# A change to a kernel

A Trainium2 kernel in Tile. Each change is traced through the code before it is run; then its result is given, and at the end why.

## The inputs

From the reference program:

~~~python
D_MODEL = 1024
BATCH = 1
SEQ = 1024
DEPTH = 1
HEAD_DIM = 64
NSA_HEADS = 8
NSA_KV = 2
NSA_REP = NSA_HEADS // NSA_KV
RWKV_HEADS = 8
NSA_WIDTH = NSA_HEADS * HEAD_DIM
RWKV_WIDTH = RWKV_HEADS * HEAD_DIM
MIX_WIDTH = NSA_WIDTH + RWKV_WIDTH
KV_WIDTH = NSA_KV * HEAD_DIM
ROPE_DIM = HEAD_DIM // 4
ROPE_THETA = 500000.0
CMP_BLOCK = 32
CMP_STRIDE = 16
CMP_HIDDEN = 256
SEL_BLOCK = 64
SEL_TOPK = 8
WINDOW = 512
Q_BLOCK = 128
DECAY_RANK = 64
ICLR_RANK = 64
RWKV_SHIFT_WIDTH = 3 * RWKV_WIDTH + DECAY_RANK + ICLR_RANK
IN_SIZES = (NSA_WIDTH, KV_WIDTH, KV_WIDTH, KV_WIDTH, KV_WIDTH, KV_WIDTH, KV_WIDTH,
            3 * NSA_HEADS, NSA_WIDTH, RWKV_SHIFT_WIDTH, RWKV_WIDTH)
IN_WIDTH = sum(IN_SIZES)
SCALE = HEAD_DIM ** -0.5
RMS_EPS = 1e-6
GN_EPS = 64e-5
NEG_INF = -1e30
FORCE_BONUS = 1e3
kernel_name = "hymba_nsa_rwkv7_hybrid"
_drawn_inputs = setup_inputs
def setup_inputs(seed: int = 0) -> dict:
    key = jax.random.key(seed)
    ks = jax.random.split(key, 24)
    f32 = jnp.float32
    def nrm(k, shape, scale):
        return jax.random.normal(k, shape, f32) * scale
    L = DEPTH
    return {
        "x": nrm(ks[0], (BATCH, SEQ, D_MODEL), 1.0),
        "norm_g": 1.0 + nrm(ks[1], (L, D_MODEL), 0.05),
        "w_in": nrm(ks[2], (L, D_MODEL, IN_WIDTH), D_MODEL ** -0.5),
        "cmp_pos_k": nrm(ks[3], (L, CMP_BLOCK, HEAD_DIM), 0.1),
        "cmp_w1_k": nrm(ks[4], (L, CMP_BLOCK * HEAD_DIM, CMP_HIDDEN), (CMP_BLOCK * HEAD_DIM) ** -0.5),
        "cmp_w2_k": nrm(ks[5], (L, CMP_HIDDEN, HEAD_DIM), CMP_HIDDEN ** -0.5),
        "cmp_pos_v": nrm(ks[6], (L, CMP_BLOCK, HEAD_DIM), 0.1),
        "cmp_w1_v": nrm(ks[7], (L, CMP_BLOCK * HEAD_DIM, CMP_HIDDEN), (CMP_BLOCK * HEAD_DIM) ** -0.5),
        "cmp_w2_v": nrm(ks[8], (L, CMP_HIDDEN, HEAD_DIM), CMP_HIDDEN ** -0.5),
        "shift_mu": jax.random.uniform(ks[9], (L, RWKV_SHIFT_WIDTH), f32),
        "decay_w0": jax.random.uniform(ks[10], (L, RWKV_WIDTH), f32, -4.0, 1.0),
        "decay_up": nrm(ks[11], (L, DECAY_RANK, RWKV_WIDTH), 0.1 * DECAY_RANK ** -0.5),
        "iclr_a0": nrm(ks[12], (L, RWKV_WIDTH), 0.5),
        "iclr_up": nrm(ks[13], (L, ICLR_RANK, RWKV_WIDTH), 0.5 * ICLR_RANK ** -0.5),
        "k_k": 0.85 + nrm(ks[14], (L, RWKV_WIDTH), 0.05),
        "k_a": 1.0 + nrm(ks[15], (L, RWKV_WIDTH), 0.05),
        "r_k": nrm(ks[16], (L, RWKV_WIDTH), 0.1),
        "gn_w": 1.0 + nrm(ks[17], (L, RWKV_WIDTH), 0.05),
        "gn_b": nrm(ks[18], (L, RWKV_WIDTH), 0.02),
        "w_out": nrm(ks[19], (L, MIX_WIDTH, D_MODEL), MIX_WIDTH ** -0.5),
        "final_g": 1.0 + nrm(ks[20], (D_MODEL,), 0.05),
    }
def setup_inputs(seed=0):
    import zlib
    import numpy as np
    out = dict(_drawn_inputs(seed))
    spreads = {}
    factors = {'cmp_pos_k': 8.0,
     'cmp_w1_k': 3.713,
     'cmp_w2_k': 3.753,
     'cmp_pos_v': 6.011,
     'decay_up': 8.0,
     'k_k': 6.378,
     'k_a': 2.952,
     'gn_w': 3.099,
     'gn_b': 7.681}
    for name, (base, spread) in spreads.items():
        noise = np.random.default_rng([zlib.crc32(name.encode()), seed]).standard_normal(out[name].shape)
        drawn = base * np.exp(spread * noise) if base else spread * noise
        out[name] = __import__('jax').numpy.asarray(drawn.astype(out[name].dtype))
    for name, factor in factors.items():
        out[name] = (out[name] * factor).astype(out[name].dtype)
    return out
~~~

## The kernel

This version passes the check below. Parts that the changes do not touch are left out, as marked.

~~~python
import math
from contextlib import ExitStack
import numpy as np
import concourse.bass as bass
import concourse.tile as tile
from concourse import mybir
from concourse.masks import make_identity
FT = mybir.dt.float32
FR = mybir.dt.float32r
BF = mybir.dt.bfloat16
I32 = mybir.dt.int32
AF = mybir.ActivationFunctionType
OP = mybir.AluOpType
AX = mybir.AxisListType
PSUM = bass.MemoryType.PSUM
DRAM = bass.MemoryType.DRAM
S = 1024
D = 1024
NEG = -1e30
C_Q, C_KC, C_VC, C_KS, C_VS, C_KW, C_VW, C_GL, C_GN, C_R = (
    0, 512, 640, 768, 896, 1024, 1152, 1280, 1304, 1816)
C_K, C_V, C_WD, C_GR = 2328, 2840, 3352, 3480
DECAY = math.exp(-0.5)
def shape_constants():
# ... lines 25 to 27 left out
    half = 8
# ... lines 29 to 34 left out
    pair = np.tile(pair, (2, 1)).astype(f32)
    tri = np.where(p[None, :] > p[:, None], f32(NEG), f32(0))
    edge = np.where(p[None, :] <= p[:, None], f32(NEG), f32(0))
# ... lines 38 to 61 left out
M_PAIR, M_ONES, M_CEN, M_LANE, M_END = 0, 128, 256, 384, 640
L_CM, L_IMP, L_END = 512, 1024, 1097
def trunk_kernel(ctx, tc, x, norm_g, w_in, cmp_pos_k, cmp_w1_k, cmp_w2_k, cmp_pos_v, cmp_w1_v,
# ... lines 65 to 67 left out
    V, A, G, T = nc.vector, nc.scalar, nc.gpsimd, nc.tensor
    def plain(a):
        return a.bitcast(FT) if a.dtype == FR else a
    def dma(o, i):
        return nc.sync.dma_start(plain(o), plain(i))
    def show(name, ap):
        if dbg and name in dbg:
            dma(dbg[name], ap)
    def pool(stack, name, side=None, space=None, bufs=1):
        kw = dict(name=name, bufs=bufs, reuse_waits="tile")
        if side:
            kw["side"] = side
        if space:
            kw["space"] = space
        return stack.enter_context(tc.tile_pool(**kw))
    const = ctx.enter_context(tc.tile_pool(name="const", bufs=1, side="left"))
    small = ctx.enter_context(tc.tile_pool(name="small", bufs=2, side="left"))
    dram = ctx.enter_context(tc.tile_pool(name="dram", bufs=1, space=DRAM))
# ... lines 86 to 88 left out
    def psJ(name="pj"):
        return jps.tile([128, 512], FT, tag="J", name=name, bufs=2)
    def st(dt=FT, name="st"):
        return pj.tile([128, 512], dt, tag="st", name=name, bufs=3)
    def mm(o, l, r, start=True, stop=True):
        return T.matmul(o, l, r, start=start, stop=stop)
    ident = const.tile([128, 128], FT, name="ident")
    make_identity(nc, ident)
    mi = pj.tile([128, M_LANE - M_ONES], FT, name="mi")
    ones2 = mi[:, 0:128]
    center = mi[:, 128:256]
    pair01 = pj.tile([128, 128], BF, name="pair01")
    rst = pj.tile([128, 512], BF, name="rst")
    G.memset(rst, 1.0)
    G.memset(rst.rearrange("p (c t) -> p c t", t=64)[:, :, 0:1], 0.0)
    cols = const.tile([128, 80], FT, name="cols")
    NP = 73
# ... lines 106 to 119 left out
    dv = const.tile([128, 13 + 4 * 4], FT, name="dv")
    def prepare_constants(prow):
        p = psJ("pcol")
        T.transpose(p[:, :NP], prow[:NP, :], ident[:NP, :NP])
        V.tensor_copy(cols[:, :NP], p[:, :NP])
        V.tensor_scalar(dv[:, 0:13], cols[:, 0:13], -1.0, 1.0, op0=OP.mult, op1=OP.add)
        V.tensor_scalar(dv[:, 13:21], cols[:, 13:21], 0.5, None, op0=OP.mult)
        V.tensor_scalar(dv[:, 21:25], cols[:, 25:29], -0.5, 1.0, op0=OP.mult, op1=OP.add)
        V.tensor_scalar(dv[:, 25:29], cols[:, 25:29], 0.5, None, op0=OP.mult)
    def mu(i):
        return cols[:, i:i + 1]
    def omm(i):
        return dv[:, i:i + 1]
    def hw0(f):
        return dv[:, 13 + f:14 + f]
    def ha0(f):
        return dv[:, 17 + f:18 + f]
    def kkc(f):
        return cols[:, 21 + f:22 + f]
    def ka1(f):
        return dv[:, 21 + f:22 + f]
    def ka2(f):
        return dv[:, 25 + f:26 + f]
    def rkc(f):
        return cols[:, 29 + f:30 + f]
    def gnw(f):
        return cols[:, 33 + f:34 + f]
    def gnb(f):
        return cols[:, 37 + f:38 + f]
    def rsqrt(pool, v, n, tag, wide=None):
        ii = pool.tile([128, n], I32, tag=tag + "i", name=tag + "i")
        y = pool.tile([128, n], FT, tag=tag + "y", name=tag + "y")
        a = pool.tile([128, n], FT, tag=tag + "a", name=tag + "a")
        V.tensor_scalar(ii, v.bitcast(I32), 1, None, op0=OP.arith_shift_right)
        if n == 1:
            hv = pool.tile([128, 1], FT, tag=tag + "h", name=tag + "h")
# ... lines 156 to 170 left out
    dQ = dram.tile([512, S], FT, name="dQ")
    dU = dram.tile([128, 3, 512], FR, name="dU")
    dQH = dram.tile([512, S], FR, name="dQH")
    dQL = dram.tile([512, S], FR, name="dQL")
    dKH = [dram.tile([128, S], FR, name=f"dKH{b}") for b in range(2)]
    dKL = [dram.tile([128, S], FR, name=f"dKL{b}") for b in range(2)]
    dKC = [dram.tile([128, S], FT, name=f"dKC{b}") for b in range(2)]
    dKF = [dram.tile([128, S], FT, name=f"dKF{b}") for b in range(2)]
    dV = dram.tile([2, S, 128], FT, name="dV")
    dSG = dram.tile([4, 128, S], FT, name="dSG")
    dS = [dram.tile([128, 512], FT, name=f"dS{n}") for n in range(8)]
    dY = dram.tile([4, 128, S], FT, name="dY")
    dSR = dram.tile([4, 128, S], FT, name="dSR")
    hh = [pj.tile([128, 8, 512], FR, name=f"hh{i}") for i in range(2)]
    hl = [pj.tile([128, 8, 512], FR, name=f"hl{i}") for i in range(2)]
    wv = w_in.rearrange("l (k p) c -> p (l k) c", p=128)
    gt = const.tile([128, 8, 24], FT, name="gt")
    def start_stage():
        sp = pool(start_stack, "start", "right")
        sps = pool(start_stack, "startps", "right", PSUM)
        gb = sp.tile([128, D], FT, name="gb")
        xr = x.rearrange("b (n p) d -> (b n) p d", p=128)
        xts = [sp.tile([128, D], FT, name=f"x{t}") for t in range(8)]
# ... lines 194 to 198 left out
        for q in range(4):
            dma(xts[q + 1], xr[q + 1])
            raw = sp.tile([128, 2, 280], FT, name=f"vr{q}")
# ... lines 202 to 206 left out
        prow = sp.tile([80, 128], FT, name="prow")
        ups = [sp.tile([128, 512], FT, name=f"up{i}") for i in range(2)]
        pair = sp.tile([128, 128], FT, name="pair")
        load_constants(prow, ups, pair)
        for raw in raws:
            h_ = sp.tile([128, 2, 280], FR, tag="vh", name="vh", bufs=4)
            l_ = sp.tile([128, 2, 280], FR, tag="vl", name="vl", bufs=4)
# ... lines 214 to 218 left out
        for t in range(8):
            xt = xts[t]
            h = sp.tile([128, D], FT, tag="h", name="h", bufs=3)
            ss = small.tile([128, 2], FT, tag="ss", name="ss", bufs=3)
            vv = small.tile([128, 1], FT, tag="vv", name="vv", bufs=3)
# ... lines 224 to 233 left out
            p = sps.tile([128, 1024], FT, tag="ht", name="ht", bufs=2)
# ... lines 235 to 255 left out
        V.tensor_scalar(gt, gt, 0.5, 0.5, op0=OP.mult, op1=OP.add)
        up = sp.tile([128, 3, 512], FR, name="up")
# ... lines 258 to 262 left out
    def load_w(pieces, name, q):
        ks = slice(4 * q, 4 * q + 4)
        raw = pj.tile([128, 4, 128], FT, tag="wr", name=name + "r", bufs=1)
        for src, n, dst in pieces:
            dma(raw[:, :, dst:dst + n], wv[:, ks, src:src + n])
        wh = pj.tile([128, 4, 128], FR, tag="wh", name=name + "h", bufs=3)
        wl = pj.tile([128, 4, 128], FR, tag="wl", name=name + "l", bufs=3)
        A.activation(wh, raw, AF.Copy)
        V.tensor_tensor(wl, raw, wh.bitcast(FT), op=OP.subtract)
        return wh, wl
    class Group:
        def __init__(self, name, pieces, use):
            self.name, self.pieces, self.use, self.w = name, pieces, use, []
        def load(self, n):
            while len(self.w) < n:
                self.w.append(load_w(self.pieces, self.name, len(self.w)))
        def run(self):
            for half in range(2):
                p = psJ("p_" + self.name)
                for k in range(8):
                    wh, wl = (t[:, k % 4, :] for t in self.w[k // 4])
                    a, b = hh[half][:, k, :], hl[half][:, k, :]
                    mm(p, wh, a, start=(k == 0), stop=False)
                    yield
                    mm(p, wl, a, start=False, stop=False)
                    yield
                    mm(p, wh, b, start=False, stop=(k == 7))
                    if k == 7:
                        self.use(p, half)
                    yield
    class Filler:
        def __init__(self, groups):
            self.groups, self.at, self.gen = groups, -1, None
        def step(self, n):
# ... lines 297 to 310 left out
        def through(self, name):
            last = [g.name for g in self.groups].index(name)
            while self.at < last or (self.at == last and self.gen is not None):
                self.step(1)
    def shifted(i, outs):
        last = []
        def use(p, half):
            mt = pj.tile([128, 513], FT, tag="mt", name="mt", bufs=1)
            if half == 0:
                G.memset(mt[:, 0:1], 0.0)
            else:
                G.tensor_copy(mt[:, 0:1], last[0])
            A.activation(mt[:, 1:513], p, AF.Copy, scale=mu(i))
            if half == 0:
                last.append(small.tile([128, 1], FT, tag="last", name="last"))
                G.tensor_copy(last[0], mt[:, 512:513])
            V.scalar_tensor_tensor(outs[half], p, omm(i), mt[:, 0:512], op0=OP.mult, op1=OP.add)
        return use
    wS = pj.tile([128, S], FR, name="wS")
    aS = pj.tile([128, S], FR, name="aS")
    up_f = {}
    state = [None]
    HP = [slice(0, 64), slice(64, 128)]
    OP_ = [slice(64, 128), slice(0, 64)]
    def r2(name, bufs, shape=(128, 512), dt=FT):
        return rw.tile(list(shape), dt, tag=name, name=name, bufs=bufs)
    def e2(name, bufs, shape=(128, 512)):
        return re.tile(list(shape), FT, tag=name, name=name, bufs=bufs)
    def s2t():
        return e2("s2", 5)
    def psb1(tag, bufs=1):
        return lambda name: rps.tile([128, 512], FT, tag=tag, name=name, bufs=bufs)
    psE, psB, psN, psC, psY = psb1("E"), psb1("B", 2), psb1("N"), psb1("C"), psb1("Y")
    def v3(t, n=64):
        return t.rearrange("p (c t) -> p c t", t=n)
    def wkv_elementwise(n):
# ... lines 347 to 350 left out
        if hf == 0:
            up_f[f] = rw.tile([128, 3, 128], FR, tag="up", name="up", bufs=2)
# ... lines 353 to 358 left out
        A.activation(cum, p, AF.Tanh, bias=hw0(f), scale=0.5)
        G.tensor_scalar(cum, cum, -0.5 * DECAY, -0.5 * DECAY, op0=OP.mult, op1=OP.add)
        V.tensor_tensor_scan(cum, rst, cum, 0.0, op0=OP.mult, op1=OP.add)
        P = s2t()
        A.activation(P, cum, AF.Exp)
        iP = s2t()
        A.activation(iP, cum, AF.Exp, scale=-1.0)
# ... lines 366 to 370 left out
        A.activation(th, p, AF.Tanh, bias=ha0(f), scale=0.5)
        sq = s2t()
        A.activation(sq, k, AF.Square, scale=kkc(f))
# ... lines 374 to 377 left out
        ss = small.tile([128, 8], FT, tag="kss", name="kss")
# ... lines 379 to 386 left out
        V.scalar_tensor_tensor(kkn, k, kkc(f), pn, op0=OP.mult, op1=OP.mult)
# ... lines 388 to 393 left out
        V.scalar_tensor_tensor(kkn, th, 1.0, kkn, op0=OP.add, op1=OP.mult)
        V.scalar_tensor_tensor(bk[:, :, 0, :], kk3, 0.5, iP3, op0=OP.mult, op1=OP.mult)
        V.tensor_scalar(th, th, ka2(f), ka1(f), op0=OP.mult, op1=OP.add)
        G.tensor_tensor(th, th, k, op=OP.mult)
# ... lines 398 to 401 left out
        V.scalar_tensor_tensor(rk, r, rkc(f), th, op0=OP.mult, op1=OP.mult)
# ... lines 403 to 406 left out
        V.tensor_tensor(sv, p, v, op=OP.mult)
        dma(dS[n], sv)
        PC = small.tile([128, 8], FT, tag="PC", name="PC", bufs=4)
# ... lines 410 to 412 left out
    def wkv_products(n):
# ... lines 414 to 417 left out
        dA = dram.tile([2, 2, 8, 32, 32], FT, tag="dA", name="dA", bufs=2)
        dT = dram.tile([2, 2, 8, 32, 32], FT, tag="dT", name="dT", bufs=2)
# ... lines 420 to 506 left out
    def wkv_chain(n):
# ... lines 508 to 514 left out
        py = psY("py")
        for c in range(8):
            pc = psC("pc")
            o = slice(c * 64, c * 64 + 64)
            z = small.tile([128, 64], FT, tag="z", name="z", bufs=1)
            s0 = small.tile([128, 64], FT, tag="s0", name="s0")
# ... lines 521 to 539 left out
            elif u["hf"] == 0:
                st_ = small.tile([128, 64], FT, tag="st", name="st", bufs=1)
# ... lines 542 to 552 left out
    def wkv_norm(n):
# ... lines 554 to 558 left out
        vv = small.tile([128, 8], FT, tag="yss", name="yss")
# ... lines 560 to 568 left out
        V.tensor_tensor(y, y, pn, op=OP.mult)
        V.scalar_tensor_tensor(y, y, gnb(f), sv, op0=OP.add, op1=OP.add)
        dma(dY[f, :, hf * 512:hf * 512 + 512], y)
        yield
    def silu2(dst):
        def use(p, half):
            o = st(name="silu")
            A.activation(o, p, AF.Tanh, scale=0.5)
            V.scalar_tensor_tensor(o, o, 1.0, p, op0=OP.add, op1=OP.mult)
            dma(dst[:, half * 512:half * 512 + 512], o)
        return use
    def split_out(scale, dfull, dh, dl, rows0):
        def use(p, half):
            hs = slice(half * 512, half * 512 + 512)
            a, ah, al = st(FT, "spa"), st(FR, "sph"), st(FR, "spl")
            A.activation(a, p, AF.Copy, scale=scale)
            A.activation(ah, a, AF.Copy)
            V.tensor_tensor(al, a, ah.bitcast(FT), op=OP.subtract)
            dma(dfull[rows0:rows0 + 128, hs], a)
            for e in range(2):
                r = slice(e * 64 + 16, e * 64 + 64)
                o = slice(rows0 + e * 64 + 16, rows0 + e * 64 + 64)
                dma(dh[o, hs], ah[r, :])
                dma(dl[o, hs], al[r, :])
# ... lines 593 to 617 left out
    def compress(b, w1, w2):
# ... lines 619 to 625 left out
        w2t = cp.tile([128, 2, 64], FT, tag="w2", name="w2", bufs=1)
        dma(w2t, w2.rearrange("l (n p) d -> p (l n) d", p=128))
        s2 = cp.tile([128, 2, 126], FT, tag="cs2", name="cs2", bufs=1)
# ... lines 629 to 644 left out
        A.activation(s2, p2, AF.Tanh, scale=0.5)
        V.scalar_tensor_tensor(s2, s2, 1.0, p2, op0=OP.add, op1=OP.mult)
# ... lines 647 to 665 left out
    K1, K2, vt = {}, {}, []
    def load_keys(b):
        ag = aq.tile([104, 8, 128], FR, tag="q2", name="ag", bufs=3).bitcast(FT).rearrange(
            "p h t -> p (h t)")
        for g in range(2):
            gs = slice(g * 64, g * 64 + 64)
            k1 = ka.tile([128, S], FR, name=f"k1{b}{g}")
            for e in range(2):
                dma(k1[e * 64:e * 64 + 64, :], dKH[b][gs, :])
            K1[b, g] = k1
        dma(ag[64:104, :], aug[b])
        for g in range(2):
            gs = slice(g * 64, g * 64 + 64)
            k2 = ka.tile([104, S], FR, name=f"k2{b}{g}")
            dma(k2[0:64, :], dKL[b][gs, :])
            A.activation(k2[64:104, :], ag[64:104, :], AF.Copy)
            K2[b, g] = k2
        t = ka.tile([128, 8, 128], FT, name=f"vt{b}")
        dma(t, dV[b].rearrange("(n p) c -> p n c", p=128))
        vt.append(t)
    def load_queries(i, n):
        L = {"n": n}
        qs = slice(i * 128, i * 128 + 128)
        hv = dQH.rearrange("(h d) t -> d h t", d=64)[:, :, qs]
        lv = dQL.rearrange("(h d) t -> d h t", d=64)[:, :, qs]
        L["qt"] = h2("qt", 2, (128, 4, 128))
        dma(L["qt"], dQ.rearrange("(r p) t -> p r t", p=128)[:, :, qs])
        L["q1"] = aq.tile([128, 8, 128], FR, tag="q1", name="q1", bufs=2)
        dma(L["q1"][0:64], hv)
        dma(L["q1"][64:128], lv)
        for b in range(2):
            L["q2", b] = aq.tile([104, 8, 128], FR, tag="q2", name="q2", bufs=3)
            dma(L["q2", b][0:64], hv)
        return L
    def compressed(i, L):
        p = psM("pcs")
        mm(p, identb, cmb[:, i:i + 1, :].to_broadcast([128, 8, 64]), stop=False)
        for j in range(4):
            mm(p[:, j * 128:(j + 1) * 128], L["qt"][:, j, :],
               kcD[:, j // 2].rearrange("p e c -> p (e c)"), start=False, stop=(j == 3))
        m8 = sm.tile([128, 8], FT, tag="m8", name="m8")
        s8 = p.rearrange("p (h c) -> p h c", c=64)
        V.tensor_reduce(m8, s8, axis=AX.X, op=OP.max)
        pe = h2("pe", 1, (128, 8, 64))
        V.tensor_tensor(pe, s8, m8.unsqueeze(2).to_broadcast([128, 8, 64]), op=OP.subtract)
        A.activation(pe, pe, AF.Exp)
        z8 = sm.tile([128, 8], FT, tag="z8", name="z8")
        V.tensor_reduce(z8, pe, axis=AX.X, op=OP.add)
        V.reciprocal(z8, z8)
        if i == 0:
            V.tensor_scalar(z8, z8, row31, None, op0=OP.mult)
        gv = gt[:, i, :].rearrange("p (h b) -> p h b", b=3)[:, :, 0]
        pw = h2("pw", 1, (128, 4, 2, 64))
        if i >= 4:
            V.tensor_tensor(pe, pe, z8.unsqueeze(2).to_broadcast([128, 8, 64]), op=OP.mult)
            sp = sm.tile([128, 2, 68], FT, tag="sp", name="sp")
            V.memset(sp[:, :, 0:4], 0.0)
# ... lines 723 to 726 left out
            im = sm.tile([128, 2, 16], FT, tag="im", name="im")
            hf_ = sm.tile([128, 2, 16], FT, tag="imh", name="imh")
# ... lines 729 to 734 left out
            for g in range(2):
                t8 = sm.tile([128, 8], FT, tag="t8", name="t8")
                V.max(t8, im[:, g, :])
                sl = sm.tile([128, 16], FT, tag="sl", name="sl")
# ... lines 739 to 742 left out
        else:
            pg = sm.tile([128, 8], FT, tag="pg", name="pg")
            V.tensor_tensor(pg, gv, z8, op=OP.mult)
        V.tensor_tensor(pw.rearrange("p r g c -> p g r c"), pe.rearrange("p (g r) c -> p g r c", g=2),
                        pg.rearrange("p (g r) -> p g r", g=2).unsqueeze(3)
                        .to_broadcast([128, 2, 4, 64]), op=OP.mult)
        p = psM("pct")
        for r in range(4):
            T.transpose(p[:, r * 128:(r + 1) * 128], pw[:, r].rearrange("p g c -> p (g c)"), ident)
        pct = h2("pct", 1)
        A.activation(pct, p, AF.Copy)
        p = psM("poc")
        for g in range(2):
            gs = slice(g * 64, g * 64 + 64)
            mm(p[gs, :], vc[gs, :], pct[gs, :])
        L["oc"] = h2("oc", 2)
        A.activation(L["oc"], p, AF.Copy)
        show(f"oc{i}", L["oc"])
    def span(i, b):
        return 0 if b == 0 else max(0, i - 4)
    def row_max(i, b, L):
        k0 = span(i, b)
        nk = i + 1 - k0
        edge = b == 1 and i >= 4
        lo = k0 + 1 if edge else k0
        q1 = L["q1"]
        bm = sm.tile([128, 8, 16], FT, tag="bm", name="bm")
        for g in range(2):
            for kt, mask in ((i, TRI),) + (((k0, EDGE),) if edge else ()):
                p = psS("pd")
                mm(p, identb, maskb[:, mask:mask + 1, :].to_broadcast([128, 4, 128]), stop=False)
                for r in range(4):
                    mm(p[:, r * 128:(r + 1) * 128], q1[:, g * 4 + r, :],
                       K1[b, g][:, kt * 128:(kt + 1) * 128], start=False, stop=(r == 3))
                j = 2 * (kt - k0)
                V.tensor_reduce(bm[:, g * 4:g * 4 + 4, j:j + 2],
                                p.rearrange("p (r b c) -> p r b c", b=2, c=64), axis=AX.X, op=OP.max)
        for c0 in range(lo, i, 4):
            w = min(4, i - c0)
            n = 4 // w
            for h0 in range(0, 8, n):
                p = psS("ps")
                for h in range(h0, h0 + n):
                    mm(p[:, (h - h0) * w * 128:(h - h0 + 1) * w * 128], q1[:, h, :],
                       K1[b, h // 4][:, c0 * 128:(c0 + w) * 128])
                j = 2 * (c0 - k0)
                V.tensor_reduce(bm[:, h0:h0 + n, j:j + 2 * w],
                                p[:, :n * w * 128].rearrange("p (h b c) -> p h b c", h=n, c=64),
                                axis=AX.X, op=OP.max)
        nm = nmt[b][L["n"] % 2]
        if b == 0 and i < 4:
            G.memset(nm[:, 64:96], 0.0)
        if b == 0 and i >= 4:
            for g in range(2):
                v = bm[:, g * 4:g * 4 + 4, :2 * nk]
                V.tensor_tensor(v, v, nm[:, 64 + 16 * g:64 + 16 * g + 2 * nk].unsqueeze(1)
                                .to_broadcast([128, 4, 2 * nk]), op=OP.add)
        V.tensor_reduce(nm[:, 96:104], bm[:, :, :2 * nk], axis=AX.X, op=OP.max, negate=True)
        p = psM("pnm")
        T.transpose(p[:104, :128], nm, ident)
        V.tensor_tensor(L["q2", b][64:104], p[64:104, None, :128].to_broadcast([40, 8, 128]),
                        rowsel[64:104, :].unsqueeze(2).to_broadcast([40, 8, 128]), op=OP.mult)
    def branch(i, b, L):
        k0 = span(i, b)
        nk = i + 1 - k0
        po = psO("po")
        acc, first = [None, None], [None, None]
        for kt in range(nk):
            w = slice((k0 + kt) * 128, (k0 + kt + 1) * 128)
            mask = TRI_T if kt == nk - 1 else EDGE_T if b == 1 and i >= 4 and kt == 0 else None
            pr = []
            for g in range(2):
                gh = slice(g * 4, g * 4 + 4)
                p = psT("pst")
                mm(p, K1[b, g][:, w], L["q1"][:, gh, :], stop=False)
                mm(p, K2[b, g][:, w], L["q2", b][:, gh, :], start=False, stop=mask is None)
                if mask is not None:
                    mm(p, identb, maskb[:, mask:mask + 1, :].to_broadcast([128, 4, 128]), start=False)
                t = h2("prob", 5)
                A.activation(t, p, AF.Exp)
                pr.append(t)
            for g in range(2):
                mm(po[g * 64:g * 64 + 64, :], vt[b][:, k0 + kt, g * 64:g * 64 + 64], pr[g],
                   start=(kt == 0), stop=(kt == nk - 1))
            for g in range(2):
                if kt == 0:
                    acc[g] = pr[g]
                elif kt == 1:
                    s = a2("acc", 2)
                    G.tensor_tensor(s, acc[g], pr[g], op=OP.add)
                    acc[g] = s
                else:
                    G.tensor_tensor(acc[g], acc[g], pr[g], op=OP.add)
        zz = sm.tile([128, 2, 4], FT, tag="zz", name="zz")
        for g in range(2):
            p = psM("pz")
            for r in range(4):
                T.transpose(p[:, r * 128:(r + 1) * 128], acc[g][:, r * 128:(r + 1) * 128], ident)
            V.tensor_reduce(zz[:, g, :], p.rearrange("p (r k) -> p r k", r=4), axis=AX.X, op=OP.add)
        rr = sm.tile([128, 4, 2], FT, tag="rr", name="rr")
        V.reciprocal(zz, zz)
        V.tensor_tensor(rr.rearrange("p r g -> p g r"), zz,
                        gt[:, i, :].rearrange("p (g r b) -> p g r b", g=2, r=4)[:, :, :, 1 + b],
                        op=OP.mult)
        wide = a2("wide", 1, (128, 8, 64))
        G.tensor_tensor(wide, rr.rearrange("p r g -> p (r g)").unsqueeze(2).to_broadcast([128, 8, 64]),
                        ones64.unsqueeze(1).to_broadcast([128, 8, 64]), op=OP.mult)
        p = psM("prt")
        for r in range(4):
            T.transpose(p[:, r * 128:(r + 1) * 128],
                        wide[:, 2 * r:2 * r + 2, :].rearrange("p a b -> p (a b)"), ident)
        rt = a2("rt", 1)
        A.activation(rt, p, AF.Copy)
        if b == 0:
            L["t"] = a2("t1", 1)
            V.tensor_tensor(L["t"], po, rt, op=OP.mult)
            G.tensor_tensor(L["t"], L["t"], L["oc"], op=OP.add)
        else:
            t = L["t"]
            sg = a2("sg", 2)
            dma(sg.rearrange("p (r t) -> p r t", r=4),
                dSG.rearrange("r p t -> p r t")[:, :, i * 128:i * 128 + 128])
            V.tensor_tensor(rt, po, rt, op=OP.mult)
            V.tensor_tensor(t, t, rt, op=OP.add)
            show(f"on{i}", t)
            V.scalar_tensor_tensor(t, t, 0.5, sg, op0=OP.mult, op1=OP.mult)
            split_mix(i, 0, t.rearrange("p (r t) -> p r t", r=4))
    wo_h, wo_l = [], []
    def load_w_out():
        wn = w_out.rearrange("l (n x) c -> (l n) x c", x=512)
        for k in range(8):
            raw = f4([128, D], FT, "wor")
            if k < 4:
                for g in range(2):
                    r0 = g * 256 + k * 64
                    dma(raw[g * 64:g * 64 + 64, :], wn[0, r0:r0 + 64, :])
            else:
                dma(raw, wn[1, (k - 4) * 128:(k - 3) * 128, :])
            h_, l_ = w4([128, D], FR, "woh"), w4([128, D], FR, "wol")
            A.activation(h_, raw, AF.Copy)
            G.tensor_tensor(l_, raw, h_.bitcast(FT), op=OP.subtract)
            wo_h.append(h_)
            wo_l.append(l_)
    xr = x.rearrange("b (n p) d -> (b n) p d", p=128)
    orr = out.rearrange("b (n p) d -> (b n) p d", p=128)
    mix = {}
    def split_mix(i, k0, src):
        mh, ml = mix[i]
        A.activation(mh[:, k0:k0 + 4, :], src, AF.Copy)
        V.tensor_tensor(ml[:, k0:k0 + 4, :], src, mh[:, k0:k0 + 4, :].bitcast(FT), op=OP.subtract)
    def mix_rwkv(i):
        qs = slice(i * 128, i * 128 + 128)
        mix[i] = [at.tile([128, 8, 128], FR, tag=n, name=n, bufs=2) for n in ("mh", "ml")]
        yr, sr = a2("yr", 1, (128, 4, 128)), a2("sg", 2, (128, 4, 128))
        dma(yr, dY.rearrange("f p t -> p f t")[:, :, qs])
        dma(sr, dSR.rearrange("f p t -> p f t")[:, :, qs])
        G.tensor_tensor(yr, yr, sr, op=OP.mult)
        A.activation(yr, yr, AF.Copy, scale=0.5)
        split_mix(i, 4, yr)
    def output(i):
        mh, ml = mix[i]
        xt = f4([128, D], FT, "xt")
        dma(xt, xr[i])
        ss = sm.tile([128, 2], FT, tag="oss", name="oss")
        for half in range(2):
            hs = slice(half * 512, half * 512 + 512)
            p = psT("pout")
            for n, k in enumerate((4, 5, 6, 7, 0, 1, 2, 3)):
                mm(p, mh[:, k, :], wo_h[k][:, hs], start=(n == 0), stop=False)
                mm(p, ml[:, k, :], wo_h[k][:, hs], start=False, stop=False)
                mm(p, mh[:, k, :], wo_l[k][:, hs], start=False, stop=(n == 7))
            V.tensor_tensor(xt[:, hs], p, xt[:, hs], op=OP.add)
            A.activation(a2("sg", 2), xt[:, hs], AF.Square, accum_out=ss[:, half:half + 1])
            if half == 0:
                yield
        G.tensor_tensor(xt[:, hs], xt[:, hs], fg[:, hs], op=OP.mult)
        vv = sm.tile([128, 1], FT, tag="ovv", name="ovv")
        V.tensor_scalar(ss[:, 0:1], ss[:, 0:1], 1.0 / D, 1e-6, op0=OP.mult, op1=OP.add)
        V.scalar_tensor_tensor(vv, ss[:, 1:2], 1.0 / D, ss[:, 0:1], op0=OP.mult, op1=OP.add)
        rs = rsqrt(sm, vv, 1, "ors")
        V.scalar_tensor_tensor(xt[:, 0:512], xt[:, 0:512], rs, fg[:, 0:512], op0=OP.mult,
                               op1=OP.mult)
        A.activation(xt[:, hs], xt[:, hs], AF.Copy, scale=rs)
        for half in range(2):
            hs = slice(half * 512, half * 512 + 512)
            dma(orr[i][:, hs], xt[:, hs])
        yield
# ... lines 930 to 935 left out
    def g_rkv(f, i):
        outs = []
        def use(p, half):
            if not outs:
                outs.append(shifted(i * 4 + f, mixed[f, i]))
            outs[0](p, half)
        mixed[f, i] = [None, None]
        def start(p, half):
            mixed[f, i][half] = e2("mix" + "rkv"[i], 3)
            use(p, half)
        return Group("rkv"[i] + str(f), [((C_R, C_K, C_V)[i] + f * 128, 128, 0)], start)
# ... lines 947 to 949 left out
        def use(p, half):
            t = ts[half] = st()
            sh(p, half)
            hs = slice(half * 512, half * 512 + 512)
            lo = st(FR)
            A.activation(t[0:64], t[0:64], AF.Tanh)
            for r, o, d in ((HP[0], HP[1], wS), (HP[1], HP[0], aS)):
                A.activation(d[r, hs], t[r], AF.Copy)
                V.tensor_tensor(lo[r], t[r], d[r, hs].bitcast(FT), op=OP.subtract)
                dma(d[o, hs], lo[r])
        return Group("wda", [(C_WD, 128, 0)], use)
    def g_gr(f):
        return Group(f"gr{f}", [(C_GR + f * 128, 128, 0)], silu2(dSR[f]))
    def g_kc(b):
        def use(p, half):
            a = st(name="kca")
            A.activation(a, p, AF.Copy)
            dma(dKC[b][:, half * 512:half * 512 + 512], a)
        return Group(f"kc{b}", [((C_KC, C_VC)[b], 128, 0)], use)
    def g_k(b):
        return Group(("ks", "kw")[b], [((C_KS, C_KW)[b], 128, 0)], split_out(1.0, dKF[b], dKH[b], dKL[b], 0))
    def g_q(r):
        return Group(f"q{r}", [(C_Q + r * 128, 128, 0)], split_out(0.125, dQ, dQH, dQL, r * 128))
    def g_gn(r):
        return Group(f"gn{r}", [(C_GN + r * 64, 64, 0), (C_GN + 256 + r * 64, 64, 64)], silu2(dSG[r]))
# ... lines 975 to 981 left out
    U = {}
    def piece(gen):
        with tc.high_priority(offset=100000):
            return next(gen, None)
    def whole(gen):
        with tc.high_priority(offset=100000):
            for _ in gen:
                pass
# ... lines 990 to 1001 left out
        for gen in (chain,) + tuple(s[2] for s in sides):
            whole(gen)
    TRI, EDGE, TRI_T, EDGE_T = range(4)
    maskb = const.tile([128, 4, 128], BF, name="maskb")
    cmb = const.tile([128, 8, 64], BF, name="cmb")
    kcD = const.tile([128, 2, 2, 64], FT, name="kcD")
    vc = const.tile([128, 64], FT, name="vc")
    cmp_stack = ExitStack()
    def c4(shape, dt, name):
        return cp.tile(shape, dt, tag="c4", name=name, bufs=7)
# ... lines 1012 to 1025 left out
    def queries_stage():
        filler.through("q3")
        rotate(8, [dQ], [dQH], [dQL])
        yield
# ... lines 1030 to 1058 left out
    sm = pool(ctx, "sm", "right", bufs=2)
    ps = pool(ctx, "ps2", "right", PSUM)
    def psb(tag, bufs):
        return lambda name: ps.tile([128, 512], FT, tag=tag, name=name, bufs=bufs)
    psT, psS, psM = psb("T", 2), psb("S", 2), psb("M", 2)
    nmt = [[ka.tile([128, 104], FT, name=f"nm{b}{j}") for j in range(2)] for b in range(2)]
    for b in range(2):
        for j in range(2):
            G.memset(nmt[b][j][:, 0:96], 0.0)
    identb = ka.tile([128, 128], BF, name="identb")
    V.tensor_copy(identb, ident)
    ones64 = ka.tile([128, 64], FT, name="ones64")
    G.memset(ones64, 1.0)
    keep = ka.tile([128, L_END - L_IMP], FT, name="keep")
    impb, row31, rowsel = keep[:, 0:64], keep[:, 64:65], keep[:, 65:73]
    aq_stack = ExitStack()
    aq = pool(aq_stack, "aq", "right")
    def h2(name, bufs, shape=(128, 512)):
        return aq.tile(list(shape), FT, tag=name, name=name, bufs=bufs)
    TILES = (1, 5, 4, 3, 6, 2, 7, 0)
    L = load_queries(TILES[0], 0)
    dma(keep, late[:, L_IMP:])
    load_keys(0)
    compressed(TILES[0], L)
    load_keys(1)
    row_max(TILES[0], 0, L)
    row_max(TILES[0], 1, L)
    filler.through("gr3")
    proj_stack.close()
    at = pool(ctx, "at", "left")
    pso = pool(ctx, "pso", "left", PSUM)
    def psO(name):
        return pso.tile([128, 512], FT, tag="O", name=name, bufs=2)
    def a2(name, bufs, shape=(128, 512)):
        return at.tile(list(shape), FT, tag=name, name=name, bufs=bufs)
    def f4(shape, dt, name):
        return at.tile(shape, dt, tag="f4", name=name, bufs=2)
    def w4(shape, dt, name):
        return at.tile(shape, dt, tag="w4", name=name, bufs=16)
    fg = a2("fg", 1, (128, D))
    dma(fg, final_g.unsqueeze(0).to_broadcast([128, D]))
    outs = [output(i) for i in TILES]
    for n, i in enumerate(TILES):
        if n:
            row_max(i, 1, L)
        if n > 1:
            next(outs[n - 2])
        if n < 7:
            j = TILES[n + 1]
            L1 = load_queries(j, n + 1)
            compressed(j, L1)
        branch(i, 0, L)
        if n < 7:
            row_max(j, 0, L1)
        mix_rwkv(i)
        branch(i, 1, L)
        if n > 1:
            next(outs[n - 2])
        if n == 0:
            load_w_out()
        L = L1
    for o in outs:
        for _ in o:
            pass
    aq_stack.close()
_INS = ['x', 'norm_g', 'w_in', 'cmp_pos_k', 'cmp_w1_k', 'cmp_w2_k', 'cmp_pos_v', 'cmp_w1_v',
        'cmp_w2_v', 'shift_mu', 'decay_w0', 'decay_up', 'iclr_a0', 'iclr_up', 'k_k', 'k_a', 'r_k',
        'gn_w', 'gn_b', 'w_out', 'final_g']
_CONST = ['rope', 'misc', 'late', 'aug']
_OUTS = [((1, 1024, 1024), 'float32')]
def kernel(**inputs):
# ... lines 1130 to 1134 left out
    for name in _INS + _CONST:
        a = np.ascontiguousarray(given[name])
        arrays[f"in_{name}_dram"] = a
        args.append(nc.dram_tensor(f"in_{name}_dram", a.shape, mybir.dt.from_np(a.dtype),
                                   kind="ExternalInput").ap())
    for i, (shape, dtype) in enumerate(_OUTS):
        dt = mybir.dt.from_np(np.dtype(dtype))
        args.append(nc.dram_tensor(f"out_{i}_dram", shape, dt, kind="ExternalOutput").ap())
# ... lines 1143 to 1148 left out
~~~

## The check

Each version is built for the chip and then run in the instruction-level simulator with its race detector on. The run must end, and the outputs must be finite and agree with the reference within bounds. A version can fail by a data race, a semaphore race, a deadlock, NaN or inf, wrong values, a read of memory that it has not written, or a refusal by the build. The simulator fills memory that was never written with NaN and refuses most reads of bytes that still belong to an earlier tile. Tile gives a tile its slot at its first write; tiles of one tag take their slots in the order in which the code first writes them, while other ready work may be reordered; a deadlock over slots is found when the kernel is built.

## Change 1, to the kernel above

~~~diff
--- before.py
+++ after.py
@@ -688,7 +688,7 @@
         qs = slice(i * 128, i * 128 + 128)
         hv = dQH.rearrange("(h d) t -> d h t", d=64)[:, :, qs]
         lv = dQL.rearrange("(h d) t -> d h t", d=64)[:, :, qs]
-        L["qt"] = h2("qt", 2, (128, 4, 128))
+        L["qt"] = h2("qt", 1, (128, 4, 128))
         dma(L["qt"], dQ.rearrange("(r p) t -> p r t", p=128)[:, :, qs])
         L["q1"] = aq.tile([128, 8, 128], FR, tag="q1", name="q1", bufs=2)
         dma(L["q1"][0:64], hv)
@@ -703,10 +703,11 @@
         for j in range(4):
             mm(p[:, j * 128:(j + 1) * 128], L["qt"][:, j, :],
                kcD[:, j // 2].rearrange("p e c -> p (e c)"), start=False, stop=(j == 3))
+        yield
         m8 = sm.tile([128, 8], FT, tag="m8", name="m8")
         s8 = p.rearrange("p (h c) -> p h c", c=64)
         V.tensor_reduce(m8, s8, axis=AX.X, op=OP.max)
-        pe = h2("pe", 1, (128, 8, 64))
+        pe = h2("pc", 2, (128, 8, 64))
         V.tensor_tensor(pe, s8, m8.unsqueeze(2).to_broadcast([128, 8, 64]), op=OP.subtract)
         A.activation(pe, pe, AF.Exp)
         z8 = sm.tile([128, 8], FT, tag="z8", name="z8")
@@ -715,7 +716,7 @@
         if i == 0:
             V.tensor_scalar(z8, z8, row31, None, op0=OP.mult)
         gv = gt[:, i, :].rearrange("p (h b) -> p h b", b=3)[:, :, 0]
-        pw = h2("pw", 1, (128, 4, 2, 64))
+        pw = h2("pc", 2, (128, 4, 2, 64))
         if i >= 4:
             V.tensor_tensor(pe, pe, z8.unsqueeze(2).to_broadcast([128, 8, 64]), op=OP.mult)
             sp = sm.tile([128, 2, 68], FT, tag="sp", name="sp")
@@ -749,7 +750,8 @@
         p = psM("pct")
         for r in range(4):
             T.transpose(p[:, r * 128:(r + 1) * 128], pw[:, r].rearrange("p g c -> p (g c)"), ident)
-        pct = h2("pct", 1)
+        yield
+        pct = h2("pc", 2)
         A.activation(pct, p, AF.Copy)
         p = psM("poc")
         for g in range(2):
@@ -758,6 +760,7 @@
         L["oc"] = h2("oc", 2)
         A.activation(L["oc"], p, AF.Copy)
         show(f"oc{i}", L["oc"])
+        yield
     def span(i, b):
         return 0 if b == 0 else max(0, i - 4)
     def row_max(i, b, L):
@@ -777,6 +780,7 @@
                 j = 2 * (kt - k0)
                 V.tensor_reduce(bm[:, g * 4:g * 4 + 4, j:j + 2],
                                 p.rearrange("p (r b c) -> p r b c", b=2, c=64), axis=AX.X, op=OP.max)
+                yield
         for c0 in range(lo, i, 4):
             w = min(4, i - c0)
             n = 4 // w
@@ -789,6 +793,7 @@
                 V.tensor_reduce(bm[:, h0:h0 + n, j:j + 2 * w],
                                 p[:, :n * w * 128].rearrange("p (h b c) -> p h b c", h=n, c=64),
                                 axis=AX.X, op=OP.max)
+                yield
         nm = nmt[b][L["n"] % 2]
         if b == 0 and i < 4:
             G.memset(nm[:, 64:96], 0.0)
@@ -802,15 +807,25 @@
         T.transpose(p[:104, :128], nm, ident)
         V.tensor_tensor(L["q2", b][64:104], p[64:104, None, :128].to_broadcast([40, 8, 128]),
                         rowsel[64:104, :].unsqueeze(2).to_broadcast([40, 8, 128]), op=OP.mult)
-    def branch(i, b, L):
+        yield
+    def row_max_pieces(i, b):
         k0 = span(i, b)
-        nk = i + 1 - k0
-        po = psO("po")
-        acc, first = [None, None], [None, None]
-        for kt in range(nk):
-            w = slice((k0 + kt) * 128, (k0 + kt + 1) * 128)
-            mask = TRI_T if kt == nk - 1 else EDGE_T if b == 1 and i >= 4 and kt == 0 else None
-            pr = []
+        edge = b == 1 and i >= 4
+        n = 4 if edge else 2
+        for c0 in range(k0 + 1 if edge else k0, i, 4):
+            n += 8 // (4 // min(4, i - c0))
+        return n + 1
+    class Branch:
+        def __init__(self, i, b, L):
+            self.i, self.b, self.L = i, b, L
+            self.k0 = span(i, b)
+            self.nk = i + 1 - self.k0
+            self.pr, self.acc, self.po = {}, None, None
+        def scores(self, kt):
+            i, b, L = self.i, self.b, self.L
+            w = slice((self.k0 + kt) * 128, (self.k0 + kt + 1) * 128)
+            mask = TRI_T if kt == self.nk - 1 else EDGE_T if b == 1 and i >= 4 and kt == 0 else None
+            pr = self.pr[kt] = h2("prob", 3, (128, 1024))
             for g in range(2):
                 gh = slice(g * 4, g * 4 + 4)
                 p = psT("pst")
@@ -818,55 +833,60 @@
                 mm(p, K2[b, g][:, w], L["q2", b][:, gh, :], start=False, stop=mask is None)
                 if mask is not None:
                     mm(p, identb, maskb[:, mask:mask + 1, :].to_broadcast([128, 4, 128]), start=False)
-                t = h2("prob", 5)
-                A.activation(t, p, AF.Exp)
-                pr.append(t)
+                A.activation(pr[:, g * 512:(g + 1) * 512], p, AF.Exp)
+        def values(self, kt):
+            if kt == 0:
+                self.po = psO("po")
+            pr = self.pr.pop(kt)
             for g in range(2):
-                mm(po[g * 64:g * 64 + 64, :], vt[b][:, k0 + kt, g * 64:g * 64 + 64], pr[g],
-                   start=(kt == 0), stop=(kt == nk - 1))
+                mm(self.po[g * 64:g * 64 + 64, :], vt[self.b][:, self.k0 + kt, g * 64:g * 64 + 64],
+                   pr[:, g * 512:(g + 1) * 512], start=(kt == 0), stop=(kt == self.nk - 1))
+            if kt == 0:
+                self.acc = pr
+            else:
+                s = a2("acc", 2, (128, 1024)) if kt == 1 else self.acc
+                G.tensor_tensor(s, self.acc, pr, op=OP.add)
+                self.acc = s
+            if kt == self.nk - 1:
+                self.ps = a2("pos", 1)
+                A.activation(self.ps, self.po, AF.Copy)
+        def finish(self):
+            i, b, L = self.i, self.b, self.L
+            zz = sm.tile([128, 2, 4], FT, tag="zz", name="zz")
             for g in range(2):
-                if kt == 0:
-                    acc[g] = pr[g]
-                elif kt == 1:
-                    s = a2("acc", 2)
-                    G.tensor_tensor(s, acc[g], pr[g], op=OP.add)
-                    acc[g] = s
-                else:
-                    G.tensor_tensor(acc[g], acc[g], pr[g], op=OP.add)
-        zz = sm.tile([128, 2, 4], FT, tag="zz", name="zz")
-        for g in range(2):
-            p = psM("pz")
+                p = psM("pz")
+                for r in range(4):
+                    T.transpose(p[:, r * 128:(r + 1) * 128],
+                                self.acc[:, g * 512 + r * 128:g * 512 + (r + 1) * 128], ident)
+                V.tensor_reduce(zz[:, g, :], p.rearrange("p (r k) -> p r k", r=4), axis=AX.X, op=OP.add)
+                yield
+            rr = sm.tile([128, 4, 2], FT, tag="rr", name="rr")
+            V.reciprocal(zz, zz)
+            V.tensor_tensor(rr.rearrange("p r g -> p g r"), zz,
+                            gt[:, i, :].rearrange("p (g r b) -> p g r b", g=2, r=4)[:, :, :, 1 + b],
+                            op=OP.mult)
+            wide = a2("wide", 1, (128, 8, 64))
+            G.tensor_tensor(wide, rr.rearrange("p r g -> p (r g)").unsqueeze(2).to_broadcast([128, 8, 64]),
+                            ones64.unsqueeze(1).to_broadcast([128, 8, 64]), op=OP.mult)
+            p = psM("prt")
             for r in range(4):
-                T.transpose(p[:, r * 128:(r + 1) * 128], acc[g][:, r * 128:(r + 1) * 128], ident)
-            V.tensor_reduce(zz[:, g, :], p.rearrange("p (r k) -> p r k", r=4), axis=AX.X, op=OP.add)
-        rr = sm.tile([128, 4, 2], FT, tag="rr", name="rr")
-        V.reciprocal(zz, zz)
-        V.tensor_tensor(rr.rearrange("p r g -> p g r"), zz,
-                        gt[:, i, :].rearrange("p (g r b) -> p g r b", g=2, r=4)[:, :, :, 1 + b],
-                        op=OP.mult)
-        wide = a2("wide", 1, (128, 8, 64))
-        G.tensor_tensor(wide, rr.rearrange("p r g -> p (r g)").unsqueeze(2).to_broadcast([128, 8, 64]),
-                        ones64.unsqueeze(1).to_broadcast([128, 8, 64]), op=OP.mult)
-        p = psM("prt")
-        for r in range(4):
-            T.transpose(p[:, r * 128:(r + 1) * 128],
-                        wide[:, 2 * r:2 * r + 2, :].rearrange("p a b -> p (a b)"), ident)
-        rt = a2("rt", 1)
-        A.activation(rt, p, AF.Copy)
-        if b == 0:
-            L["t"] = a2("t1", 1)
-            V.tensor_tensor(L["t"], po, rt, op=OP.mult)
-            G.tensor_tensor(L["t"], L["t"], L["oc"], op=OP.add)
-        else:
-            t = L["t"]
-            sg = a2("sg", 2)
-            dma(sg.rearrange("p (r t) -> p r t", r=4),
-                dSG.rearrange("r p t -> p r t")[:, :, i * 128:i * 128 + 128])
-            V.tensor_tensor(rt, po, rt, op=OP.mult)
-            V.tensor_tensor(t, t, rt, op=OP.add)
-            show(f"on{i}", t)
-            V.scalar_tensor_tensor(t, t, 0.5, sg, op0=OP.mult, op1=OP.mult)
-            split_mix(i, 0, t.rearrange("p (r t) -> p r t", r=4))
+                T.transpose(p[:, r * 128:(r + 1) * 128],
+                            wide[:, 2 * r:2 * r + 2, :].rearrange("p a b -> p (a b)"), ident)
+            if b == 0:
+                L["t"] = a2("t1", 1)
+                V.tensor_tensor(L["t"], p, self.ps, op=OP.mult)
+                G.tensor_tensor(L["t"], L["t"], L["oc"], op=OP.add)
+            else:
+                t = L["t"]
+                sg = a2("sg", 2)
+                dma(sg.rearrange("p (r t) -> p r t", r=4),
+                    dSG.rearrange("r p t -> p r t")[:, :, i * 128:i * 128 + 128])
+                V.tensor_tensor(self.ps, p, self.ps, op=OP.mult)
+                V.tensor_tensor(t, t, self.ps, op=OP.add)
+                show(f"on{i}", t)
+                V.scalar_tensor_tensor(t, t, 0.5, sg, op0=OP.mult, op1=OP.mult)
+                split_mix(i, 0, t.rearrange("p (r t) -> p r t", r=4))
+            yield
     wo_h, wo_l = [], []
     def load_w_out():
         wn = w_out.rearrange("l (n x) c -> (l n) x c", x=512)
@@ -899,18 +919,20 @@
         G.tensor_tensor(yr, yr, sr, op=OP.mult)
         A.activation(yr, yr, AF.Copy, scale=0.5)
         split_mix(i, 4, yr)
-    def output(i):
+    def output(i, tags=(0, 0)):
         mh, ml = mix[i]
         xt = f4([128, D], FT, "xt")
         dma(xt, xr[i])
         ss = sm.tile([128, 2], FT, tag="oss", name="oss")
         for half in range(2):
             hs = slice(half * 512, half * 512 + 512)
-            p = psT("pout")
+            p = (psP, psM)[tags[half]]("pout")
             for n, k in enumerate((4, 5, 6, 7, 0, 1, 2, 3)):
                 mm(p, mh[:, k, :], wo_h[k][:, hs], start=(n == 0), stop=False)
                 mm(p, ml[:, k, :], wo_h[k][:, hs], start=False, stop=False)
                 mm(p, mh[:, k, :], wo_l[k][:, hs], start=False, stop=(n == 7))
+                if n < 7:
+                    yield
             V.tensor_tensor(xt[:, hs], p, xt[:, hs], op=OP.add)
             A.activation(a2("sg", 2), xt[:, hs], AF.Square, accum_out=ss[:, half:half + 1])
             if half == 0:
@@ -1061,6 +1083,7 @@
     def psb(tag, bufs):
         return lambda name: ps.tile([128, 512], FT, tag=tag, name=name, bufs=bufs)
     psT, psS, psM = psb("T", 2), psb("S", 2), psb("M", 2)
+    PEQ = {mybir.EngineType.PE}
     nmt = [[ka.tile([128, 104], FT, name=f"nm{b}{j}") for j in range(2)] for b in range(2)]
     for b in range(2):
         for j in range(2):
@@ -1079,16 +1102,20 @@
     L = load_queries(TILES[0], 0)
     dma(keep, late[:, L_IMP:])
     load_keys(0)
-    compressed(TILES[0], L)
+    for _ in compressed(TILES[0], L):
+        pass
     load_keys(1)
-    row_max(TILES[0], 0, L)
-    row_max(TILES[0], 1, L)
+    for b in range(2):
+        for _ in row_max(TILES[0], b, L):
+            pass
     filler.through("gr3")
     proj_stack.close()
     at = pool(ctx, "at", "left")
     pso = pool(ctx, "pso", "left", PSUM)
     def psO(name):
-        return pso.tile([128, 512], FT, tag="O", name=name, bufs=2)
+        return pso.tile([128, 512], FT, tag="O", name=name, bufs=1)
+    def psP(name):
+        return pso.tile([128, 512], FT, tag="P", name=name, bufs=1)
     def a2(name, bufs, shape=(128, 512)):
         return at.tile(list(shape), FT, tag=name, name=name, bufs=bufs)
     def f4(shape, dt, name):
@@ -1097,29 +1124,65 @@
         return at.tile(shape, dt, tag="w4", name=name, bufs=16)
     fg = a2("fg", 1, (128, D))
     dma(fg, final_g.unsqueeze(0).to_broadcast([128, D]))
-    outs = [output(i) for i in TILES]
-    for n, i in enumerate(TILES):
-        if n:
-            row_max(i, 1, L)
-        if n > 1:
-            next(outs[n - 2])
-        if n < 7:
-            j = TILES[n + 1]
-            L1 = load_queries(j, n + 1)
-            compressed(j, L1)
-        branch(i, 0, L)
-        if n < 7:
-            row_max(j, 0, L1)
-        mix_rwkv(i)
-        branch(i, 1, L)
-        if n > 1:
-            next(outs[n - 2])
-        if n == 0:
-            load_w_out()
-        L = L1
-    for o in outs:
-        for _ in o:
-            pass
+    outs = [output(i, (0, n > 5)) for n, i in enumerate(TILES)]
+    class Side:
+        def __init__(self):
+            self.pieces = []
+        def add(self, gen, n, start=0.0, stop=1.0):
+            for k in range(n):
+                self.pieces.append((start + (stop - start) * (k + 0.5) / n, len(self.pieces), gen))
+        def at(self, gen, steps, nk):
+            for k in steps:
+                self.pieces.append((min(0.95, k / nk), len(self.pieces), gen))
+        def emit(self, upto):
+            self.pieces.sort(key=lambda x: x[:2])
+            while self.pieces and self.pieces[0][0] <= upto:
+                next(self.pieces.pop(0)[2], None)
+    late_values = []
+    def run(br, side):
+        for kt in range(br.nk):
+            br.scores(kt)
+            late_values.append((br, kt))
+            side.emit((kt + 0.6) / br.nk)
+            if len(late_values) > 1:
+                u, k = late_values.pop(0)
+                u.values(k)
+            side.emit((kt + 1) / br.nk)
+    before = None
+    with tc.manual_schedule(engines=PEQ):
+        for n, i in enumerate(TILES):
+            L1 = None
+            if n < 7:
+                j = TILES[n + 1]
+                L1 = load_queries(j, n + 1)
+            for b in range(2):
+                side = Side()
+                br = Branch(i, b, L)
+                if before is not None:
+                    side.at(before.finish(), (1.2, 1.6, 3.0), br.nk)
+                if b == 0:
+                    if n:
+                        side.add(row_max(i, 1, L), row_max_pieces(i, 1), 0.0, 0.8)
+                    if n < 7:
+                        side.add(compressed(j, L1), 3, 0.0, 0.9)
+                elif n < 7:
+                    side.add(row_max(j, 0, L1), row_max_pieces(j, 0), 0.0, 0.8)
+                if n > 1:
+                    side.add(outs[n - 2], 8)
+                if b == 1:
+                    mix_rwkv(i)
+                run(br, side)
+                before = br
+                if n == 0 and b == 1:
+                    load_w_out()
+            L = L1
+        u, k = late_values.pop(0)
+        u.values(k)
+        fin = before.finish()
+        for m, o in enumerate(outs[6:]):
+            for k, _ in enumerate(o):
+                if m == 0 and k in (4, 6, 12):
+                    next(fin)
     aq_stack.close()
 _INS = ['x', 'norm_g', 'w_in', 'cmp_pos_k', 'cmp_w1_k', 'cmp_w2_k', 'cmp_pos_v', 'cmp_w1_v',
         'cmp_w2_v', 'shift_mu', 'decay_w0', 'decay_up', 'iclr_a0', 'iclr_up', 'k_k', 'k_a', 'r_k',
~~~

### Trace

**Step 1. The diff, hunk by hunk.**
- `load_queries`: tag "qt" goes from 2 slots to 1.
- `compressed`: becomes a generator with three yields. `pe`, `pw` and `pct` share tag "pc" with 2 slots.
- `row_max`: yields after each reduce and once at the end. `row_max_pieces` counts those yields.
- `branch` becomes `Branch` with `scores`, `values` and `finish`. "prob" becomes 3 slots of [128, 1024] and "acc" 2 slots of [128, 1024]. "pos" (1 slot) replaces "rt".
- `output`: yields inside its k loop, and `pout` moves from T to P or M.
- PSUM: "O" drops to 1 slot and "P" is added with 1.
- Driver: `Side` spreads pieces over positions, `run` delays `values` by one step, and PE is under `manual_schedule`.

**Step 2. PSUM banks.** T 2 + S 2 + M 2 + O 1 + P 1 = 8 banks of 2 KiB. The old sum was 6 + 2 = 8, so the space is the same.

**Step 3. Do the piece counts match the yields?**
- `row_max` with i=7, b=1: k0=3 with an edge gives 4 reduces. `range(4, 7, 4)` gives w=3, n=1, so 8 more, plus the final yield: 13. `row_max_pieces` gives 4 + 8//1 + 1 = 13.
- `row_max` with i=0: 2 + 1 = 3 in both.
- `compressed`: 3 yields, and `add(..., 3, ...)`.
- `output`: 7 + 1 in half 0, 7 + 1 in half 1, 16 in all. `side.add(outs[n - 2], 8)` runs in both b, giving 16.
- `finish`: 3 yields for 3 steps.

Every position is below 1.0 and the last `emit` passes 1.0, so nothing is dropped.

**Step 4. Can `finish` run before the last `values` of its branch?** That call is popped after `side.emit(0.6/nk)` of the next run's trip 0. The first finish position is `min(0.95, 1.2/nk)`: 0.95 for nk=1 against 0.6, and 0.6 for nk=2 against 0.3. `emit(1/nk)`, which follows `values`, is below 1.2/nk for nk ≥ 2. So `self.acc` and `self.ps` exist before `finish` reads them. After the loop, `u.values(k)` precedes `fin`.

**Step 5. Do 3 "prob" slots suffice with PE in fixed order?**
- First branch (i=1, nk=2): scores(0)=p0, scores(1)=p1, values(0) sets acc=p0.
- Next branch: scores(0)=p2 takes the third slot. Then values(1) of the first branch runs `G.tensor_tensor(s, self.acc, pr)`, after which p0 and p1 are free. scores(1) then takes p0.
- Middle trip of nk=8: before scores(3), values(1) has released p0 and p1; only p2 is pending.
- Last (i=0, nk=1 twice): A is pending, B is the second tile, and A stays as acc until `finish`. Two are live.

Each release is emitted before the write that needs it, so no PE instruction waits on a later PE instruction.

**Step 6. "acc", "pos" and bank O.** A branch allocates acc at values(1); the one before it is read by the `pz` transposes of the same run, so at most two are live. `po` of the next branch waits for `A.activation(self.ps, self.po, ...)`. That copy waits for the "pos" slot, released by the preceding branch's third finish piece. All three finish pieces fall inside one run, before that run's own last `values` in the following run. The chain points backward only.

**Step 7. M has two slots: can held tiles block it?** `compressed` holds `pcs` or `pct` over a yield, one at a time. `pz`, `prt`, `pnm` and `poc` are each drained in their own piece. Even if a `pz` had to wait for the slot of `pcs`, the reads of `pcs` are on VectorE, which is outside `PEQ`, and need no later matmul. At the tail, `pout` half 1 of outs[6] begins at its ninth step, so `prt` at k=12 takes the other slot. No cycle.

**Step 8. "mh"/"ml" with 2 slots.** `mix_rwkv(i)` writes tile n before the second half of outs[n-2] is emitted, so the third tile waits for later matmuls. Is PE behind it? Matmuls on mix[n] come in trip n+2, and `split_mix(i, 0, ...)` runs in trip n+1. The waiting instructions are on ScalarE and VectorE, where other ready work may go ahead. PE reaches the end of outs[n-2] unaided, which frees the slot.

**Step 9. Other tags.**
- "qt": `compressed` of tile n finished its matmuls in trip n-1, before the load of n+1.
- "pc": pe and pw fill both slots. pct takes pe's slot after the `pw` multiply, and the next pe takes pw's after the transposes, which precede the yield.
- "oc": tile n is read in trip n, b=1, while n+1 is written in b=0. Two are live.
- "t1": read in finish(n,1) during trip n+1, b=0, before the next write in b=1.
- "q2": the second tile of n+1 waits for branch(n,0) scores; its first PE use is in trip n+1.
- "f4": each output ends in its own trip, so 2 slots hold.
- "P": half 1 waits for the half 0 add, emitted before the yield.

**Step 10. SBUF space, in bytes per partition.**
- Change: aq −2048 (qt), −2048 (pc), +2048 (prob); at +4096 (acc), with rt and pos cancelling. Net +2048.
- at: 98304 without mh/ml, plus 16384, is 114688.
- aq: 12288+8192+2048+4096+12288+4096 = 43008.
- ka, as printed, about 43456; sm about 3520; const 5056; small about 2300.
- Sum about 212030, against the Trainium skill's SBUF page figure of about 208 KiB usable, 212992.

It fits by roughly 1 KiB. The left-out lines may add tags, so this stays the narrowest point; the printed lines do not exceed the limit.

**Step 11. Operands and PSUM flags.** `V.tensor_tensor(L["t"], p, self.ps)` has one PSUM input, which the PSUM page allows; the second is SBUF. GpSimd touches only SBUF tiles. `po` and `pout` now accumulate across interleaved matmuls. That page says the first matmul's flag clears only its own bank and quadrants; each accumulation has its own bank, and the two g halves of `po` lie in different quadrants.

**Step 12. Values.** `prt` × `ps` is the old `po` × `rt` with the copied side swapped. Halves `g * 512` match between `scores`, `values` and `finish`. Selection columns of `nm` come from `compressed` in b=0, before `row_max(j, 0, L1)` in b=1. outs[7] reads mix[0] after `fin` has ended.

**Step 13. Weighing.** No fault follows from the printed lines. The riskiest access is the write of `prob` in strict PE order, closed by the add in `values` releasing both tiles before the fourth is needed. The remaining doubt is the space margin. The forecast is a pass.

Verdict before the run: it passes the check (chance of passing: 81 in 100).

### Result

The version passed the check. It also gave the right result on a Trainium2 chip.

## Why change 1 passed

A near version deadlocked:

~~~text
DeadlockException: Deadlock detected!
Tile q2_8468 (needed by I-8469, InstDMACopy from kernel.py::72) is waiting for a slot of tag 'q2' (without tag= or offset=, a tile's tag is its name) of pool 'aq' (bufs=3); all of that tag's slots are held by q2_8053, q2_8055, q2_8466.
Tile q1_8897 (needed by I-8898, InstDMACopy from kernel.py::72) is waiting for a slot of tag 'q1' (without tag= or offset=, a tile's tag is its name) of pool 'aq' (bufs=2); all of that tag's slots are held by q1_8050, q1_8463.
[cut]
~~~

From that version to this one:

~~~diff
--- before.py
+++ after.py
@@ -689,5 +689,5 @@
         hv = dQH.rearrange("(h d) t -> d h t", d=64)[:, :, qs]
         lv = dQL.rearrange("(h d) t -> d h t", d=64)[:, :, qs]
-        L["qt"] = h2("qt", 2, (128, 4, 128))
+        L["qt"] = h2("qt", 1, (128, 4, 128))
         dma(L["qt"], dQ.rearrange("(r p) t -> p r t", p=128)[:, :, qs])
         L["q1"] = aq.tile([128, 8, 128], FR, tag="q1", name="q1", bufs=2)
@@ -708,5 +708,5 @@
         s8 = p.rearrange("p (h c) -> p h c", c=64)
         V.tensor_reduce(m8, s8, axis=AX.X, op=OP.max)
-        pe = h2("pe", 1, (128, 8, 64))
+        pe = h2("pc", 2, (128, 8, 64))
         V.tensor_tensor(pe, s8, m8.unsqueeze(2).to_broadcast([128, 8, 64]), op=OP.subtract)
         A.activation(pe, pe, AF.Exp)
@@ -717,5 +717,5 @@
             V.tensor_scalar(z8, z8, row31, None, op0=OP.mult)
         gv = gt[:, i, :].rearrange("p (h b) -> p h b", b=3)[:, :, 0]
-        pw = h2("pw", 1, (128, 4, 2, 64))
+        pw = h2("pc", 2, (128, 4, 2, 64))
         if i >= 4:
             V.tensor_tensor(pe, pe, z8.unsqueeze(2).to_broadcast([128, 8, 64]), op=OP.mult)
@@ -752,5 +752,5 @@
             T.transpose(p[:, r * 128:(r + 1) * 128], pw[:, r].rearrange("p g c -> p (g c)"), ident)
         yield
-        pct = h2("pct", 1)
+        pct = h2("pc", 2)
         A.activation(pct, p, AF.Copy)
         p = psM("poc")
@@ -845,5 +845,5 @@
                 self.acc = pr
             else:
-                s = a2("acc", 1, (128, 1024)) if kt == 1 else self.acc
+                s = a2("acc", 2, (128, 1024)) if kt == 1 else self.acc
                 G.tensor_tensor(s, self.acc, pr, op=OP.add)
                 self.acc = s
@@ -1132,4 +1132,7 @@
             for k in range(n):
                 self.pieces.append((start + (stop - start) * (k + 0.5) / n, len(self.pieces), gen))
+        def at(self, gen, steps, nk):
+            for k in steps:
+                self.pieces.append((min(0.95, k / nk), len(self.pieces), gen))
         def emit(self, upto):
             self.pieces.sort(key=lambda x: x[:2])
@@ -1157,6 +1160,5 @@
                 br = Branch(i, b, L)
                 if before is not None:
-                    at_ = min(0.9, 1.3 / br.nk)
-                    side.add(before.finish(), 3, at_, 1.0)
+                    side.at(before.finish(), (1.2, 1.6, 3.0), br.nk)
                 if b == 0:
                     if n:
~~~

The tightest place is the add in `values(1)`. Until `G.tensor_tensor(s, self.acc, pr, op=OP.add)` has its "acc" slot, two of the three "prob" tiles stay held. `a2("acc", 2, (128, 1024))` gives that slot while the previous branch's sum still awaits its `pz` transposes. `side.at(before.finish(), (1.2, 1.6, 3.0), br.nk)` also puts both transposes at trip 1, before `values(1)` at trip 2.

The near version had one slot and spread `finish` over the run. For nk = 7, `at_` is 0.186 and the pieces fall at 0.321, 0.593 and 0.864. `values(1)` follows the first piece only. `scores(3)` then fills both T banks, and its Exp lacks a "prob" slot. `scores(4)` waits for T, and under `manual_schedule(engines=PEQ)` the second `pz` stands behind it. For nk = 5 or 6 that piece comes before `scores(4)`.

The message shows later waiters: q2_8053 and q1_8050 are still held, so q2_8468 and q1_8897 cannot load. That fits a branch stuck in its scores, likely tile 6 with b = 0; the cut message does not name the "acc" wait. By count either change alone breaks the cycle (not run). The rule, from the message and the code: a slot is freed only after its tile's last access, and under `manual_schedule(engines=PEQ)` PE keeps written order.

The trace in hindsight. The forecast was right. Steps 5 and 6 decided it together: three "prob" slots hold because the add frees two, and "at most two are live" fits the two "acc" slots. Recounted, the 13 yields, the 8 banks, 43008 and 114688 bytes, and the finish positions agree.

Step 5 takes the add's slot for granted until step 6, and step 6 does not work out that both `pz` pieces precede `values(1)`; that order is a second guard.

The result settles step 10's margin of about 1 KiB, which leaned on left-out lines for `small`, and the M-slot and "mh"/"ml" orders of steps 7 and 8.

To carry over. When work is delayed or interleaved on an engine held to written order, find for each slot's new writer the position of the old tile's last access, and run the longest loop: here the near version's positions jam at nk = 7 but not at 5 or 6.
